# A change to a kernel

A Trainium2 kernel in raw Bass. Each change is traced through the code before it is run; then its result is given, and at the end why.

## The inputs

From the reference program:

~~~python
D_MODEL = 1024
BATCH = 1
SEQ = 512
DEPTH = 2
D_ATTN = 512
ATTN_HEADS = 4
ATTN_QK_DIM = 64
ATTN_V_DIM = 128
Q_BLOCK = 128
REL_BUCKETS = 32
REL_MAX_DISTANCE = 128
SUBLN_EPS = 1e-5
D_HYENA = 512
HYENA_ORDER = 2
HYENA_SHORT_CONV = 3
N_DIRS = 2
FILTER_BANDS = 16
FILTER_EMB = 2 * FILTER_BANDS + 1
FILTER_WIDTH = 64
FAST_DECAY_PCT = 0.3
SLOW_DECAY_PCT = 1.5
DECAY_TARGET = 1e-2
NORM_EPS = 1e-6
FILTER_CH = N_DIRS * HYENA_ORDER * D_HYENA
W_IN_COLS = 4 * D_ATTN + 4 * D_HYENA + 2 * D_MODEL
GDN_HEADS = 4
GDN_DK = 128
GDN_DV = 128
GDN_CHUNK = 64
CONV_K = 4
MLA_HEADS = 8
MLA_Q_LORA = 384
MLA_KV_LORA = 256
MLA_NOPE = 128
MLA_ROPE = 64
MLA_DV = 128
ROPE_THETA = 10000.0
LRU_WIDTH = 512
LRU_BLOCKS = 8
LRU_BW = LRU_WIDTH // LRU_BLOCKS
RG_C = 8.0
RMS_EPS = 1e-6
L2_EPS = 1e-6
GDN_WIDTH = GDN_HEADS * GDN_DV
MLA_WIDTH = MLA_HEADS * MLA_DV
MIX_WIDTH = GDN_WIDTH + MLA_WIDTH + LRU_WIDTH
MLA_QK = MLA_NOPE + MLA_ROPE
IN_WIDTH = sum(IN_SPLITS)
def setup_inputs(seed=0):
    out = dict(first_inputs(seed))
    for name, value in second_inputs(seed + 1).items():
        if name != "x":
            out[name + "_2"] = value
    return out
def setup_inputs(seed=0):
    import zlib
    import numpy as np
    out = dict(_drawn_inputs(seed))
    spreads = {}
    factors = {'conv_b': 6.359,
     'flt_b1': 3.507,
     'flt_b2': 2.712,
     'flt_freq': 8.0,
     'norm_gain_2': 8.0,
     'gdn_out_norm_2': 8.0,
     'mla_q_norm_2': 8.0,
     'mla_kv_norm_2': 8.0,
     'lru_conv_b_2': 4.9,
     'lru_b_r_2': 27.911,
     'lru_b_i_2': 8.0,
     'final_norm_2': 26.775}
    for name, (base, spread) in spreads.items():
        noise = np.random.default_rng([zlib.crc32(name.encode()), seed]).standard_normal(out[name].shape)
        drawn = base * np.exp(spread * noise) if base else spread * noise
        out[name] = __import__('jax').numpy.asarray(drawn.astype(out[name].dtype))
    for name, factor in factors.items():
        out[name] = (out[name] * factor).astype(out[name].dtype)
    return out
~~~

## The kernel

This version passes the check below. Parts that the changes do not touch are left out, as marked.

~~~python
import math
from contextlib import ExitStack
import numpy as np
import concourse.bass as bass
from concourse import mybir
ALU = mybir.AluOpType
ACT = mybir.ActivationFunctionType
AX = mybir.AxisListType
F32 = mybir.dt.float32
F32R = mybir.dt.float32r
P = 128
S = 512
D = 1024
KT = D // P
NT = S // P
DEPTH = 2
NCONST = 5
H = 4
# ... lines 19 to 22 left out
BUCKETS = 32
SPAN = (NT - 1) * P + S
# ... lines 25 to 29 left out
NC_ = S // CH
MH = 8
# ... lines 32 to 37 stand in the diff
TWO_PI = 2.0 * math.pi
PI_HI = float(np.float32(6.28125))
# ... lines 40 to 47 left out
def columns(parts):
    at, n = {}, 0
    for name, k in parts:
        at[name] = n
        n += k
    return at, n
COL_A, NCOL_A = columns([("pre", 8), ("post", 8), ("subln", 1), ("cw", 36), ("cb", 12), ("fb", 8)])
COL_B, NCOL_B = columns([("norm", 8), ("gw", 48), ("gout", 1), ("qn", 3), ("kvn", 2), ("lw", 16), ("lb", 4),
# ... lines 56 to 74 left out
def psum_plan():
    jobs = [("ss", "A0")] + [("bias", h, half) for h in range(H) for half in range(2)]
# ... lines 77 to 106 left out
    for l in range(DEPTH):
        jobs += [("ss", f"B{l}")] + [("lx", l, j) for j in range(4)] + [("gc", l, j) for j in range(4)]
        jobs += [("lg", l, j, gate) for j in range(4) for gate in range(2)]
        jobs += [("gc", l, j) for j in range(4, 8)] + [("gba", l)] + [("gc", l, j) for j in range(8, 12)]
        jobs += [("lz", l, j) for j in range(4)] + [("l2", l, 0), ("mq", l, 0), ("l2", l, 1), ("mq", l, 1), ("mq", l, 2)]
        jobs += [("lb", l, j) for j in range(8)] + [("gN", l)]
        jobs += [("gB", l, h, r) for h in range(H) for r in (1, 0)] + [("mkv", l, j) for j in range(3)]
# ... lines 114 to 120 stand in the diff
        for ck in range(NC_):
            jobs += [("vn", l, ck), ("qn", l, ck)] + ([("su", l, ck)] if ck < NC_ - 1 else []) + [("oc", l, ck)]
        jobs += [("kn", l, h) for h in range(MH)] + [("on", l)]
        jobs += [("vv", l, h) for h in range(MH)] + [("nb", l, h) for h in range(H)]
# ... lines 125 to 145 left out
def load_order():
    at = {job: n for n, job in enumerate(psum_plan())}
# ... lines 148 to 152 left out
    for l in range(DEPTH):
        todo += [(at["flt", l, 0, 3, 1] + 0.3, "filter weights", l), (at["u", l, 9] + 0.3, "park", l),
                 (at["iy", l, 0, 3] + 0.3, "unpark", l),
                 (at["iy", l, 1, 3] + 0.3, "bias", l), (at["os", l, H - 1] + 0.3, "x in", f"A{l}"),
                 (at["ps", l] + 0.3, "x out", f"A{l}"), (at["mo", l, MH - 1] + 0.4, "x in", f"B{l}")]
        if l:
            todo += [(at["os", l - 1, H - 1] + 0.4, "layer", l), (at["wo2", l - 1, KT - 1] + 0.3, "x out", f"B{l - 1}")]
    todo += [(at["ps", DEPTH - 1] + 0.2, "gate blocks", 0), (at["mo", 0, MH - 1] + 0.3, "gate blocks", 1)]
    return [what for _, *what in sorted(todo)]
# ... lines 162 to 168 stand in the diff
    "mlp_arg": (DEPTH, 3), "mlp_sb": (DEPTH, 3), "decay": (DEPTH, ORDERS, 4), "pq1": (DEPTH, ORDERS, 4),
    "hg": (DEPTH, ORDERS), "yeo": (DEPTH, ORDERS, 4), "z_out": (DEPTH, ORDERS, 4), "zh_used": (DEPTH, 4),
    "ga_sig": (DEPTH, 2), "gh_sig": (DEPTH, 2), "gated": (DEPTH, KT), "post_sq": (DEPTH, KT),
    "lx_mid": (DEPTH, 4), "lru_y": (DEPTH,), "loga": (DEPTH, 4), "la": (DEPTH, 4), "lt": (DEPTH, 4), "lv": (DEPTH, 4),
    "lsq": (DEPTH, 4), "lh": (DEPTH, 4), "ga_dt": (DEPTH,), "ga_y": (DEPTH,), "lz_used": (DEPTH, 4),
# ... lines 174 to 180 left out
def program(nc, t):
    ctx = ExitStack()
    with ctx:
        def sb(name, shape):
            return ctx.enter_context(nc.sbuf_tensor(name, shape, F32))
        def sem(name):
            return ctx.enter_context(nc.semaphore(name))
        h_hi = sb("h_hi", [P, KT, S])
        h_lo = sb("h_lo", [P, KT, S])
# ... lines 190 to 194 left out
        colA = sb("colA", [P, DEPTH, NCOL_A])
        colB = sb("colB", [P, DEPTH, NCOL_B])
        ones = sb("ones", [P, P])
        onecol = sb("onecol", [P, 2 * H])
        rs = sb("rs", [P, S])
        tmp = sb("tmp", [P, 2, S])
        small = sb("small", [P, 64])
        lamv = sb("lamv", [P, 4, 64])
# ... lines 203 to 213 stand in the diff
                at[name] = n
                n += size
            assert n <= ARENA, n
            return at
# ... lines 218 to 225 left out
        ra = region([("dft", 1280), ("idft", 1024), ("uc", 6144), ("q", 2048), ("k", 2048), ("v", 2048), ("za", 2048)])
# ... lines 227 to 244 left out
        biasT, za = view(rt, "bias", H, SPAN), view(ra, "za", 4, S)
        LG, WW, WT, oA = view(rt, "L", 2, 2, S), view(rt, "W", 2, S), view(rt, "WT", 2, 4, S), view(rt, "o", 4, S)
        PH = arena[:, ra["uc"] + 2048:ra["uc"] + 6144].rearrange("p (k s) -> p k s", k=KT)
        PA = arena[:, ra["q"]:ra["q"] + 4096].rearrange("p (k s) -> p k s", k=KT)
# ... lines 249 to 254 stand in the diff
                     ("kbe", 2048), ("XT", 2048), ("X", 2048), ("q", 2048), ("k", 2048), ("qg", 2048), ("at", 2048),
                     ("Pm", 2048), ("Mt", 2048), ("spare", 1536), ("gN", 64), ("egl", H * NC_)])
        oa, oc = view(rb, "oa", 4, S), view(rb, "oc", 4, S)
        cq, ckv, kr = view(rb, "mq", 3, S), view(rb, "mkv", 2, S), view(rb, "kr", S)
# ... lines 259 to 264 left out
        Pm, Mt = view(rb, "Pm", 4, H, P), view(rb, "Mt", 4, H, P)
# ... lines 266 to 272 left out
        gates = arena[0:H, rb["kbe"]:rb["kbe"] + 4 * S].rearrange("p (n s) -> p n s", n=4)
        tmp4 = arena[0:H, rb["Mt"]:rb["Mt"] + 2 * S].rearrange("p (n s) -> p n s", n=2)
        qr = view(rb, "v", 4, S)
        qn, kn = view({"qn": rb["lt"]}, "qn", MH, S), view({"kn": rb["XT"]}, "kn", MH, S)
        vn, PT = view({"vn": rb["q"]}, "vn", MH, S), view({"PT": rb["qg"]}, "PT", 2, 4, S)
        ob, pm = view({"ob": rb["Pm"]}, "ob", MH, S), view(rb, "spare", 3, S)
        zm, zg = qn, kn
        xs = {"A0": tiles8(HYENA), "A1": tiles8(HYENA), "B0": tiles8(HYENA), "B1": tiles8(rb["q"]), "F": tiles8(rb["q"])}
        hs = {"A0": tiles8(HYENA + KT * S), "B1": tiles8(rb["q"] + KT * S)}
# ... lines 282 to 288 stand in the diff
        neg = con[:, CON["neg"]:CON["neg"] + P]
        cosT = con[:, CON["cos"]:CON["cos"] + S]
# ... lines 291 to 306 left out
        const_in = sem("const_in")
# ... lines 308 to 323 left out
        def up(name, *index):
            raised[name] += 1
            assert raised[name] == count(name, *index), (name, index)
            return steps[name]
        def after(name, *index):
            return steps[name], count(name, *index)
        def bank(*job):
            return banks[PLACE[job][0]]
        def filled(*job):
            return bank_full[PLACE[job][0]]
# ... lines 334 to 337 left out
        def read(*job):
            return bank_read[PLACE[job][0]], PLACE[job][1]
        block = ctx.enter_context(nc.Block())
        @block.sync
        def _(sp):
            for half in range(2):
# ... lines 344 to 350 stand in the diff
                    if n >= 2:
# ... lines 352 to 420 left out
        def _(pe):
            mm = nc.tensor.matmul
# ... lines 423 to 478 left out
            for l in range(DEPTH):
# ... lines 480 to 496 left out
                def tile(g, j):
                    if g in SPLIT:
                        split_tile(g, l, j)
                        return
                    per, kt, src = {"pa": (2, 4, za), "ph": (2, 4, uc)}[g]
                    ps = take(g, l, j)
                    w = direct_w((g, l, j - j % per), kt)
                    for k in range(kt):
                        ins = mm(ps[:, 0:S], w[:, j % per, k, :], src[:, k, :], start=k == 0, stop=k == kt - 1)
                    ins.then_inc(filled(g, l, j), 1)
# ... lines 507 to 534 left out
                for o in range(ORDERS):
# ... lines 536 to 554 left out
                    for r in (0, 2, 1, 3):
                        pe.wait_ge(*after("yeo", l, o, (0, 2, 1, 3).index(r)))
                        for ct in range(4):
# ... lines 558 to 560 left out
                            if r == RES - 1:
                                ins.then_inc(filled("iy", l, o, ct), 1)
# ... lines 563 to 565 left out
                for h in range(H):
# ... lines 567 to 570 left out
                    ins.then_inc(filled("vt", l, h), 1)
                for j in range(2, 4):
                    tile("zh", j)
                def scores(h, i):
                    for cc in range(2):
                        ps = take("s", l, h, i, cc)
                        mm(ps[:, 0:S], qA[64 * cc:64 * cc + 64, h, i * P:(i + 1) * P],
                                    kA[64 * cc:64 * cc + 64, h, :], start=True, stop=True).then_inc(filled("s", l, h, i, cc), 1)
                def turn_w(h, i):
# ... lines 580 to 583 left out
                    ins.then_inc(filled("wt", l, h, i), 1)
                def values(h):
# ... lines 586 to 590 left out
                    ins.then_inc(filled("o", l, h), 1)
# ... lines 592 to 618 left out
            for l in range(DEPTH):
                ph = f"B{l}"
                column_sums(("ss", ph), [(hs[ph][:, k, :], ("sq", ph, k)) for k in range(KT)])
                def tile(g, j=None):
                    if g in SPLIT:
                        split_tile(*((g, l) if j is None else (g, l, j)))
                        return
                    per, kt, src = {"qn": (2, 3, cq), "qr": (2, 3, cq), "kn": (4, 2, ckv)}[g]
                    ps = take(g, l, j)
                    w = direct_w((g, l, j - j % per), kt)
# ... lines 629 to 634 stand in the diff
                        pe.wait_ge(*after(*waits[n]))
                        ins = mm(ps[0:H, 0:S], onecol[:, H - 1 - n:2 * H - 1 - n], src, start=n == 0, stop=n == H - 1)
                    ins.then_inc(filled(*job), 1)
# ... lines 638 to 642 left out
                for j in range(4):
                    for gate in range(2):
# ... lines 645 to 649 left out
                        ins.then_inc(filled("lg", l, j, gate), 1)
# ... lines 651 to 655 left out
                for j in range(4):
                    tile("lz", j)
                row_sums(("l2", l, 0), [l2sq[:, n, :] for n in range(H)], [("l2_sq", l, n) for n in range(H)])
                tile("mq", 0)
# ... lines 660 to 671 stand in the diff
                for tt in range(NT):
                    for r in range(4):
# ... lines 674 to 683 stand in the diff
                    pe.wait_ge(*read("lb", l, j))
                for kind, other in (("kk", kB), ("qk", qB)):
                    for tt in range(NT):
# ... lines 687 to 690 left out
                        ins.then_inc(filled(kind, l, tt), 1)
                def natural(kind, src):
                    for tt in range(NT):
# ... lines 694 to 696 left out
                        ins.then_inc(filled(kind, l, tt), 1)
                column_sums(("qs", l), [(cqs[:, j, :], ("cq_sq", l, j)) for j in range(3)])
                column_sums(("ks", l), [(l2sq[:, j, :], ("cq_sq", l, 3 + j)) for j in range(2)])
                for tt in range(NT):
                    ps = take("X0", l, tt)
                    pe.wait_ge(*after("XT0", l, tt))
                    for h in range(H):
# ... lines 704 to 713 stand in the diff
                        pe.wait_ge(*(read("dX", l, n - 1, tt) if n > 1 else read("X0", l, tt)))
# ... lines 715 to 720 stand in the diff
                        pe.wait_ge(*read("P", l, n, tt))
                        pe.wait_ge(*(read("dXT", l, n - 1, tt) if n > 1 else after("XT0", l, tt)))
# ... lines 723 to 725 left out
                        ins.then_inc(filled("dXT", l, n, tt), 1)
                        if n < len(LEVELS) - 1:
# ... lines 728 to 731 left out
                            ins.then_inc(filled("dX", l, n, tt), 1)
                tile("qr", 3)
                pe.wait_ge(*read("kN", l, NT - 1))
                pe.wait_ge(*read("vN", l, NT - 1))
                for tt in range(NT):
# ... lines 737 to 740 left out
                    ins.then_inc(filled("w", l, tt), 1)
# ... lines 742 to 744 left out
                    ins.then_inc(filled("u_", l, tt), 1)
# ... lines 746 to 748 left out
                for ck in range(NC_):
# ... lines 750 to 756 left out
                    ins.then_inc(filled("vn", l, ck), 1)
                    tile("qn", ck)
                    pe.wait_ge(*read("vn", l, ck))
                    if ck < NC_ - 1:
# ... lines 761 to 764 left out
                        ins.then_inc(filled("su", l, ck), 1)
# ... lines 766 to 771 left out
                    ins.then_inc(filled("oc", l, ck), 1)
# ... lines 773 to 776 left out
                for h in range(MH):
                    ps = take("vv", l, h)
                    w = direct_w(("vv", l, h - h % 4), 2)
                    for tt in range(NT):
                        for k in range(2):
                            ins = mm(ps[:, tt * P:(tt + 1) * P], ckv[:, k, tt * P:(tt + 1) * P], w[:, h % 4, k, :],
                                     start=k == 0, stop=k == 1)
                    ins.then_inc(filled("vv", l, h), 1)
                for h in range(H):
# ... lines 786 to 792 stand in the diff
                    ps = take("ms", l, h, i)
                    mm(ps[:, 0:n], qn[:, h, i * P:(i + 1) * P], kn[:, h, 0:n], start=True, stop=False)
                    mm(ps[:, 0:n], qr[off:off + ROPE, h // 2, i * P:(i + 1) * P], kr[off:off + ROPE, 0:n],
                                start=False, stop=True).then_inc(filled("ms", l, h, i), 1)
                def mturn(h, i):
# ... lines 798 to 801 left out
                    ins.then_inc(filled("mt", l, h, i), 1)
                def mvalues(h):
# ... lines 804 to 808 left out
                    ins.then_inc(filled("mo", l, h), 1)
# ... lines 810 to 835 left out
        def _(act):
            a = nc.scalar.activation
            steps_done = [0]
            def link(ins):
                steps_done[0] += 1
                ins.then_inc(act_step, 1)
                act.wait_ge(act_step, steps_done[0])
            act.dma_start(onehot, t["onehot"]).then_inc(bias_in, 16)
            act.dma_start(relb[:, :], t["rel_bias"]).then_inc(bias_in, 16)
            def split_weights(n):
                act.wait_ge(raw_in[n % 2], 16 * (n // 2 + 1))
                f = KT * width(split[n])
                a(w_hi[:, n % 2, 0:f].bitcast(F32R), wraw[:, n % 2, 0:f], ACT.Copy).then_inc(hi_done, 1)
            def await_split(*job):
                act.wait_ge(*full(*job))
                if SPLIT_AT[job] + 2 < len(split):
                    split_weights(SPLIT_AT[job] + 2)
            def parts_hi(ph, src, wait):
                for k in range(KT):
                    act.wait_ge(*wait(k))
                    a(h_hi[:, k, :].bitcast(F32R), src[:, k, :], ACT.Copy).then_inc(up("h_hi", PARTS[ph], k), 1)
            def squares(ph, x_done):
                for k in range(KT):
                    if ph in ("B1", "F"):
                        await_split("wo2", NORMS[ph] - 3, k)
                    act.wait_ge(*x_done(k))
                    a(hs[ph][:, k, :], xs[ph][:, k, :], ACT.Square).then_inc(up("sq", ph, k), 1)
                    act.wait_ge(*after("sq", ph, k))
# ... lines 864 to 867 left out
            act.wait_ge(*after("ones"))
# ... lines 869 to 871 left out
            for h in range(H):
                for half in range(2):
# ... lines 874 to 879 stand in the diff
                if l:
# ... lines 881 to 883 left out
                def keep(g, j):
                    dst = {"q": qA, "k": kA, "v": vA, "gh": PH, "ga": PA}[g]
                    await_split(g, l, j)
                    a(dst[:, j, :], bank(g, l, j)[:, 0:S], ACT.Copy, scale=0.125 if g == "q" else 1.0).then_inc(release(g, l, j), 1)
                    act.wait_ge(*read(g, l, j))
                def conv_mid(j):
                    await_split("u", l, j)
# ... lines 891 to 905 left out
                def filter_twos(turn):
                    if turn:
                        act.wait_ge(*after("hg", l, 0))
                    for part in range(2):
                        act.wait_ge(*full("fs", l, turn, 2 * part + 1))
                        a(tmp[:, part, :], bank("fs", l, turn, 2 * part + 1)[:, :], ACT.Copy).then_inc(release("fs", l, turn, 2 * part + 1), 1)
# ... lines 912 to 932 left out
                def signal_twos(o):
                    act.wait_ge(*after("hg", l, 1))
                    for n, (part, r) in enumerate(US_SUMS):
                        if r >= 2:
                            act.wait_ge(*full("us", l, o, n))
                            a(u23[:, part, r - 2, :], bank("us", l, o, n)[:, :], ACT.Copy).then_inc(release("us", l, o, n), 1)
# ... lines 939 to 946 left out
                def gate_a(h):
                    await_split("za", l, h)
                    a(za[:, h, :], bank("za", l, h)[:, 0:S], ACT.Silu).then_inc(release("za", l, h), 1)
                    act.wait_ge(*read("za", l, h))
                def gate_h(j):
                    await_split("zh", l, j)
# ... lines 953 to 1030 left out
                for j in range(KT):
                    await_split("wo", l, j)
                    a(PH[:, j, :], bank("wo", l, j)[:, 0:S], ACT.Copy).then_inc(release("wo", l, j), 1)
# ... lines 1034 to 1036 left out
            for l in range(DEPTH):
# ... lines 1038 to 1043 left out
                def keep(job, dst):
                    if job[0] in SPLIT:
                        await_split(*job)
                    else:
                        act.wait_ge(*full(*job))
                    a(dst, bank(*job)[:, 0:S], ACT.Copy).then_inc(release(*job), 1)
                    act.wait_ge(*read(*job))
                def conv_mid(j):
                    await_split("gc", l, j)
# ... lines 1053 to 1067 left out
                for j in range(4):
                    await_split("lx", l, j)
                    a(lu[:, j, :], bank("lx", l, j)[:, 0:S], ACT.Identity, scale=cb("lw", 12 + j),
                               bias=cb("lb", j)).then_inc(up("lx_mid", l, j), 1)
# ... lines 1072 to 1076 left out
                for j in range(4):
                    for gate, dst, bcol in ((0, lr, "br"), (1, li, "bi")):
                        act.wait_ge(*full("lg", l, j, gate))
                        a(dst[:, j, :], bank("lg", l, j, gate)[:, 0:S], ACT.Sigmoid, bias=cb(bcol, j)).then_inc(release("lg", l, j, gate), 1)
# ... lines 1081 to 1088 left out
                await_split("gba", l)
                link(a(gates[:, 0, :], bank("gba", l)[0:H, 0:S], ACT.Sigmoid))
                a(tmp4[:, 1, :], bank("gba", l)[32:32 + H, 0:S], ACT.Copy).then_inc(release("gba", l), 1)
# ... lines 1092 to 1096 left out
                a(small[0:H, 44:45], heads4[:, l, 0:1], ACT.Exp).then_inc(up("ga_y", l), 1)
                for j in range(4):
# ... lines 1099 to 1109 stand in the diff
                    if j == 3:
# ... lines 1111 to 1119 stand in the diff
                    a(l2sq[:, j % 4, :], gqkv(j), ACT.Square).then_inc(up("l2_sq", l, j), 1)
                row_root(("l2", l, 0), row_q, 1)
# ... lines 1122 to 1128 stand in the diff
                a(gates[:, 3, :], tmp4[:, 1, :], ACT.Exp).then_inc(up("exp_rest", l), 1)
                keep(("mq", l, 1), cq[:, 1, :])
                keep(("mq", l, 2), cq[:, 2, :])
                act.wait_ge(*full("gN", l))
                a(gN[:, :], bank("gN", l)[:, 0:64], ACT.Copy).then_inc(release("gN", l), 1)
                for h in range(H):
                    act.wait_ge(*full("gB", l, h, 1))
                    a(qg[:, h, :], bank("gB", l, h, 1)[:, 0:S], ACT.Exp).then_inc(up("egb", l, h), 1)
                for tt in range(NT):
                    act.wait_ge(*read("gB", l, H - 1, 1))
# ... lines 1139 to 1141 left out
                await_split("mkv", l, 2)
# ... lines 1143 to 1148 left out
                for tt in range(NT):
                    act.wait_ge(*full("X0", l, tt))
                    a(X[:, tt, :, :], bank("X0", l, tt)[:, :].rearrange("p (h i) -> p h i", h=H), ACT.Copy).then_inc(release("X0", l, tt), 1)
                    act.wait_ge(*read("X0", l, tt))
                def turn_queries(h):
                    act.wait_ge(*full("qr", l, h))
# ... lines 1155 to 1162 stand in the diff
                            act.wait_ge(*full("dX", l, n - 1, tt))
# ... lines 1164 to 1169 stand in the diff
                    a(wT[:, tt, :, :], bank("w", l, tt)[:, :].rearrange("p (h i) -> p h i", h=H), ACT.Copy).then_inc(release("w", l, tt), 1)
                    act.wait_ge(*read("w", l, tt))
                    act.wait_ge(*full("u_", l, tt))
                    a(uB[:, tt, :, :], bank("u_", l, tt)[:, :].rearrange("p (h i) -> p h i", h=H), ACT.Copy).then_inc(release("u_", l, tt), 1)
                    act.wait_ge(*read("u_", l, tt))
                for ck in range(NC_):
                    keep(("qn", l, ck), qn[:, ck, :])
                    act.wait_ge(*full("oc", l, ck))
                    a(oa[:, :, ck * CH:(ck + 1) * CH],
                               bank("oc", l, ck)[:, 0:H * CH].rearrange("p (h i) -> p h i", h=H), ACT.Copy).then_inc(release("oc", l, ck), 1)
# ... lines 1180 to 1197 left out
                def mkeep(h, i):
# ... lines 1199 to 1201 left out
                    a(PT[:, h % 2, 0:i + 1, i * P:(i + 1) * P],
                               bank("mt", l, h, i)[:, 0:(i + 1) * P].rearrange("p (k q) -> p k q", k=i + 1), ACT.Copy).then_inc(release("mt", l, h, i), 1)
                    act.wait_ge(*read("mt", l, h, i))
                def keep_values(h):
                    act.wait_ge(*full("mo", l, h))
                    a(ob[:, h, :], bank("mo", l, h)[:, 0:S], ACT.Copy).then_inc(release("mo", l, h), 1)
# ... lines 1208 to 1227 left out
        def _(dve):
            v = nc.vector
            steps_done = [0]
            def link(ins):
                steps_done[0] += 1
                ins.then_inc(dve_step, 1)
                dve.wait_ge(dve_step, steps_done[0])
# ... lines 1235 to 1239 left out
            v.memset(relw[:, :, :], 0.0).then_inc(up("ones",), 1)
            dve.wait_ge(*after("ones",))
            dve.wait_ge(const_in, 16 * NCONST)
            dve.wait_ge(bias_in, 32)
            for h in range(H):
                v.tensor_scalar(relw[:, h, :], relw[:, h, :], relb[:, h:h + 1], None, ALU.add).then_inc(up("relb", h), 1)
# ... lines 1246 to 1464 left out
            for l in range(DEPTH):
# ... lines 1466 to 1500 left out
                for j in range(4):
                    dve.wait_ge(*read("lg", l, j, 0))
# ... lines 1503 to 1511 left out
                    dve.wait_ge(*after("lv", l, j))
# ... lines 1513 to 1518 stand in the diff
                    dve.wait_ge(*after("lsq", l, j))
                    dve.wait_ge(*read("lg", l, j, 1))
                    link(v.tensor_tensor(li[:, j, :], li[:, j, :], lu[:, j, :], ALU.mult))
# ... lines 1522 to 1527 stand in the diff
                link(v.tensor_tensor(gates[:, 3, :], gates[:, 3, :], tmp4[:, 0, :], ALU.add))
                link(v.tensor_scalar(gates[:, 3, :], gates[:, 3, :], small[0:H, 44:45], -1.0, ALU.mult, ALU.mult))
                link(v.memset(tmp4[:, 1, :], 1.0))
                link(v.memset(tmp4[:, 1, 0:S:CH], 0.0))
                link(v.tensor_tensor_scan(gates[:, 1, :], tmp4[:, 1, :], gates[:, 3, :], 0.0, ALU.mult, ALU.add))
# ... lines 1533 to 1544 stand in the diff
                for j in range(8):
# ... lines 1546 to 1551 stand in the diff
                    n = (tt * 4 + r) * 4 + h
                    return gN[:, n:n + 1]
                for h in range(H):
                    dve.wait_ge(*after("egb", l, h))
                    for tt in range(NT):
                        ins = v.tensor_scalar(dtm[:, tt, h, :], bank("gB", l, h, 1)[:, tt * P:(tt + 1) * P],
                                                 gcol(tt, 1, h), 0.0, ALU.subtract, ALU.min)
                        if tt == NT - 1:
                            ins.then_inc(release("gB", l, h, 1), 1)
                            dve.wait_ge(*read("gB", l, h, 1))
# ... lines 1562 to 1566 left out
                for h in range(H):
                    dve.wait_ge(*full("gB", l, h, 0))
                    v.tensor_tensor(ltm[:, :, h, :], dtm[:, :, h, :], bank("gB", l, h, 0)[:, 0:S].rearrange("p (t i) -> p t i", t=NT), ALU.mult).then_inc(release("gB", l, h, 0), 1)
                    dve.wait_ge(*read("gB", l, h, 0))
# ... lines 1571 to 1578 left out
                v.tensor_tensor(kr[:, :], kr[:, :], tmp[:, 0, :], ALU.add).then_inc(up("kr", l), 1)
# ... lines 1580 to 1586 left out
                def second_level(tt):
                    v.tensor_tensor(Mt[:, tt, :, :], ltm[:, tt, :, :], bh(lvl(1)), ALU.mult).then_inc(up("Mt", l, tt), 1)
# ... lines 1589 to 1600 left out
                for tt in range(NT):
# ... lines 1602 to 1605 left out
                    v.tensor_tensor(XT[:, tt, :, :], bh(ident), Mt[:, tt, :, :], ALU.subtract).then_inc(up("XT0", l, tt), 1)
# ... lines 1607 to 1616 left out
                def rotate(h):
                    dve.wait_ge(*after("qr_rot", l, h))
                    v.tensor_tensor(qr[:, h, :], bank("qr", l, h)[:, 0:S], cosT, ALU.mult).then_inc(release("qr", l, h), 1)
                    link(v.tensor_tensor(tmp[:, h % 2, :], tmp[:, h % 2, :], sinT, ALU.mult))
                    dve.wait_ge(*read("qr", l, h))
                    v.tensor_tensor(qr[:, h, :], qr[:, h, :], tmp[:, h % 2, :], ALU.add).then_inc(up("qr_sb", l, h), 1)
# ... lines 1623 to 1630 stand in the diff
                        if not last:
                            dve.wait_ge(*full("dX", l, n, tt))
                        v.tensor_tensor(XT[:, tt, :, :], XT[:, tt, :, :], bank("dXT", l, n, tt)[:, :].rearrange("p (h i) -> p h i", h=H), ALU.subtract).then_inc(release("dXT", l, n, tt), 1)
                        dve.wait_ge(*read("dXT", l, n, tt))
# ... lines 1635 to 1640 stand in the diff
                        for j in range(3):
                            v.scalar_tensor_tensor(cq[:, j, :], cq[:, j, :], cb("qn", j), rs[:, :], ALU.mult, ALU.mult).then_inc(up("cq_norm", l, j), 1)
                            dve.wait_ge(*after("cq_norm", l, j))
# ... lines 1644 to 1654 left out
                for ck in range(NC_):
# ... lines 1656 to 1660 left out
                    v.tensor_tensor(vnew[part, tt % 2, :, :], uB[part, tt, :, :], bank("vn", l, ck)[part, :].rearrange("p (h i) -> p h i", h=H), ALU.subtract).then_inc(release("vn", l, ck), 1)
                    dve.wait_ge(*read("vn", l, ck))
                    if ck < NC_ - 1:
# ... lines 1664 to 1666 left out
                        for h in range(H):
# ... lines 1668 to 1671 left out
                                ins.then_inc(release("su", l, ck), 1)
                                dve.wait_ge(*read("su", l, ck))
# ... lines 1674 to 1680 stand in the diff
                                           ALU.mult, ALU.mult).then_inc(release("nb", l, h), 1)
                todo = [(h, i) for h in range(MH) for i in range(NT)]
# ... lines 1683 to 1704 left out
                for j in range(8):
                    dve.wait_ge(*after("z_silu", l, j // 4))
                    if j < 4:
                        dve.wait_ge(*read("nb", l, j))
# ... lines 1709 to 1724 left out
        def _(pool):
# ... lines 1726 to 1741 left out
            for n in range(len(split)):
# ... lines 1743 to 1747 left out
                if n in starts:
                    ph, src = starts[n]
                    for k in range(0, KT, 2):
                        pool.wait_ge(*after("h_hi", PARTS[ph], k))
                        nc.gpsimd.tensor_tensor(h_lo[:, k, :].bitcast(F32R), src[:, k, :], h_hi[:, k, :],
                                                ALU.subtract).then_inc(up("h_lo", PARTS[ph], k // 2), 1)
# ... lines 1754 to 1757 left out
def buckets():
    rel = np.arange(-(S - 1), S)
    nb = BUCKETS // 2
# ... lines 1761 to 1804 left out
def kernel(**inputs):
# ... lines 1806 to 1812 left out
        return np.stack([np.concatenate([cols(f(l)) for f in parts], 1) for l in range(DEPTH)], 1)
# ... lines 1814 to 1827 left out
    whole.update(pa=x["w_pa"], ph=x["w_ph"], wo=x["w_out"], qn=uq[..., :P].reshape(DEPTH, QL, -1),
                 qr=uq[..., P:].reshape(DEPTH, QL, -1), kn=ukv[..., :P].reshape(DEPTH, KVL, -1),
# ... lines 1830 to 1836 left out
    w_split = np.stack([chunk(job[0], job[1], job[2] if len(job) > 2 else 0,
                              rows=slice(D, 2 * D) if job[0] == "wo2" else slice(None)) for job in split])
    w_direct = np.stack([chunk(a[0], a[1], a[2], b[2] - a[2] + 1,
                               rows=slice(0, D) if a[0] == "wo2" else slice(None)) for a, b in direct])
    lru = np.zeros((DEPTH, P, 2, 4, ROPE), np.float32)
    for g, n in enumerate(("lru_w_r_2", "lru_w_i_2")):
# ... lines 1843 to 1851 stand in the diff
        "colA": table(lambda l: x["pre_norm"][l], lambda l: x["post_norm"][l], lambda l: x["subln"][l],
                       lambda l: x["conv_w"][l], lambda l: x["conv_b"][l], lambda l: x["flt_bias"][l]),
        "colB": table(lambda l: x["norm_gain_2"][l], lambda l: x["gdn_conv_w_2"][l], lambda l: x["gdn_out_norm_2"][l],
# ... lines 1855 to 1873 left out
    rows = nc.dram_tensor("bias_rows", (H, P, 1024), F32).ap()
# ... lines 1875 to 1879 left out
~~~

## The check

Each version is built for the chip and then run in the instruction-level simulator with its race detector on. The run must end, and the outputs must be finite and agree with the reference within bounds. A version can fail by a data race, a semaphore race, a deadlock, NaN or inf, wrong values, a read of memory that it has not written, or a refusal by the build. The simulator fills memory that was never written with NaN and refuses most reads of bytes that still belong to an earlier tile.

## Change 1, to the kernel above

~~~diff
--- before.py
+++ after.py
@@ -32,6 +32,7 @@
 QL, KVL = 384, 256
 ROPE = 64
 GATES = 32 + H
+PAIR = 32 + H
 LB = 8
 LAM_INIT = [0.8 - 0.6 * math.exp(-0.3 * l) for l in range(DEPTH)]
 LEVELS = [1, 2, 4, 8, 16, 32]
@@ -114,7 +115,7 @@
         jobs += [(g, l, tt) for g in ("kk", "qk") for tt in range(NT)]
         jobs += [("qs", l), ("ks", l)] + [("X0", l, tt) for tt in range(NT)]
         for n in range(1, len(LEVELS)):
-            jobs += ([("qr", l, n - 3)] if n >= 3 else []) + [("P", l, n, tt) for tt in range(NT)]
+            jobs += [("P", l, n, tt) for tt in range(NT)] + ([("qr", l, n - 3)] if n >= 3 else [])
             jobs += [(TURN_AT[n], l, tt) for tt in range(NT)] if n in TURN_AT else []
             jobs += [(g, l, n, tt) for tt in range(NT) for g in (("dXT", "dX") if n < len(LEVELS) - 1 else ("dXT",))]
         jobs += [("qr", l, 3)] + [(g, l, tt) for tt in range(NT) for g in ("w", "u_")]
@@ -162,7 +163,7 @@
 NORMS = {"A0": 0, "A1": 1, "B0": 2, "B1": 3, "F": 4}
 LV = len(LEVELS)
 STEPS = {
-    "ones": (), "relb": (H,), "sq": (5, KT), "h": (5, KT), "h_hi": (8, KT), "h_lo": (8, KT // 2), "h_lo_odd": (8, KT // 2),
+    "ones": (), "sel": (), "gc_rows": (DEPTH,), "beta_rows": (DEPTH,), "relb": (H,), "sq": (5, KT), "h": (5, KT), "h_hi": (8, KT), "h_lo": (8, KT // 2), "h_lo_odd": (8, KT // 2),
     "post": (DEPTH, KT), "x": (DEPTH, KT // 2), "x_odd": (DEPTH, KT // 2),
     "lam_sums": (DEPTH, 2), "lam_exp": (DEPTH,), "uc_mid": (DEPTH, 12),
     "lmax": (DEPTH, H, NT, 2), "exp": (DEPTH, H, NT, 2), "w": (DEPTH, H, NT), "o_sq": (DEPTH, H), "ya": (DEPTH, H),
@@ -203,11 +204,12 @@
         mlpw = sb("mlpw", [FW, 3, FW])
         mlpc = sb("mlpc", [FW, 4])
         heads4 = sb("heads4", [H, DEPTH, 2])
-        sel = sb("sel", [H, H * P])
+        sel = sb("sel", [PAIR, H * P])
         relb = sb("relb", [BUCKETS, H])
         banks = [ctx.enter_context(nc.psum_tensor(f"bank{i}", [P, 512], F32)) for i in range(8)]
         ARENA = 31488
-        arena = sb("arena", [P, ARENA])
+        with nc.sbuf_tensor("arena", [P, ARENA], F32) as arena:
+            pass
         def region(plan):
             at, n = {}, 0
             for name, size in plan:
@@ -249,6 +251,12 @@
         onehot = arena[0:BUCKETS, ra["q"]:ra["q"] + 1024]
         relw = arena[0:BUCKETS, ra["q"] + 1024:ra["q"] + 1536].rearrange("p (h n) -> p h n", h=H)
         wide = arena[:, ra["k"]:ra["k"] + H * 1024].rearrange("p (h n) -> p h n", h=H)
+        def typed(name, at, n):
+            if at > typed_to[0]:
+                sb(f"under_{name}", [P, at - typed_to[0]])
+            typed_to[0] = at + n
+            return sb(name, [P, n])
+        typed_to = [0]
         def tiles8(at):
             return arena[:, at:at + KT * S].rearrange("p (k s) -> p k s", k=KT)
         rb = region([("oa", 2048), ("oc", 2048), ("mq", 1536), ("mkv", 1024), ("kr", 512), ("v", 2048), ("lt", 2048),
@@ -282,7 +290,10 @@
         hs.update({"A1": hs["A0"], "B0": hs["A0"], "F": hs["B1"]})
         lu, lr, li, la, lbb = (view(rb, n, 4, S) for n in ("lt", "XT", "X", "qg", "at"))
         lw = arena[:, rb["spare"]:rb["spare"] + 512].rearrange("p (g j c) -> p g j c", g=2, j=4)
-        row_q, row_k = rs[0:H, :], tmp[0:H, 1, :]
+        row_q, row_k = rs[0:H, :], arena[0:H, rb["Mt"] + 2 * S:rb["Mt"] + 3 * S]
+        rows = typed("rows", rb["spare"], 3 * S)[0:PAIR, :].rearrange("p (n s) -> p n s", n=3)
+        rows_all = rows
+        sel_raw = arena[0:PAIR, ra["za"]:ra["za"] + H * P]
         gN, egl = view(rb, "gN", 64), view(rb, "egl", H, NC_)
         ident = con[:, CON["ident"]:CON["ident"] + P]
         incl = con[:, CON["incl"]:CON["incl"] + P]
@@ -344,7 +355,7 @@
                 k = slice(4 * half, 4 * half + 4)
                 sp.dma_start(xs["A0"][:, k, :], t["xT"].rearrange("(k p) s -> p k s", p=P)[:, k, :]).then_inc(x_first[half], 16)
             for dst, src in ((con[:, :], t["con"]),
-                             (colA[:, :, :], t["colA"]), (colB[:, :, :], t["colB"]), (sel[:, :], t["sel"]), (heads4[:, :, :], t["heads4"])):
+                             (colA[:, :, :], t["colA"]), (colB[:, :, :], t["colB"]), (sel_raw, t["sel"]), (heads4[:, :, :], t["heads4"])):
                 sp.dma_start(dst, src).then_inc(const_in, 16)
             for kind, n in load_order():
                 if kind == "split":
@@ -629,6 +640,9 @@
                     for k in range(kt):
                         ins = mm(ps[:, 0:S], w[:, j % per, k, :], src[:, k, :], start=k == 0, stop=k == kt - 1)
                     ins.then_inc(filled(g, l, j), 1)
+                def broadcast(ps, h, n):
+                    return mm(ps[:, 0:S], sel[:, h * P:(h + 1) * P].bitcast(F32R), rows[:, n, :].bitcast(F32R),
+                              start=True, stop=True)
                 def row_sums(job, srcs, waits):
                     ps = take(*job)
                     for n, src in enumerate(srcs):
@@ -660,12 +674,13 @@
                 row_sums(("l2", l, 1), [l2sq[:, n, :] for n in range(H)], [("l2_sq", l, H + n) for n in range(H)])
                 tile("mq", 1)
                 tile("mq", 2)
+                if l == 0:
+                    pe.wait_ge(*after("sel"))
                 for j in range(8):
                     ps = take("lb", l, j)
                     if j % 4 == 0:
                         pe.wait_ge(*after("l2_inv", l, j // 4))
-                    mm(ps[:, 0:S], sel[:, (j % 4) * P:(j % 4 + 1) * P], (row_q, row_k)[j // 4],
-                       start=True, stop=True).then_inc(filled("lb", l, j), 1)
+                    broadcast(ps, j % 4, j // 4).then_inc(filled("lb", l, j), 1)
                 ps = take("gN", l)
                 pe.wait_ge(*after("beta_decay", l))
                 pe.wait_ge(*after("exp_rest", l))
@@ -674,10 +689,12 @@
                         o_ = (tt * 4 + r) * 4
                         ins = nc.tensor.transpose(ps[:, o_:o_ + 4], gates[:, r, tt * P:(tt + 1) * P], ident[0:H, 0:H])
                 ins.then_inc(filled("gN", l), 1)
+                pe.wait_ge(*after("gc_rows", l))
+                pe.wait_ge(*after("beta_rows", l))
                 for h in range(H):
                     for r in (1, 0):
                         ps = take("gB", l, h, r)
-                        mm(ps[:, 0:S], sel[:, h * P:(h + 1) * P], gates[:, r, :], start=True, stop=True).then_inc(filled("gB", l, h, r), 1)
+                        broadcast(ps, h, 2 * r).then_inc(filled("gB", l, h, r), 1)
                 for j in range(3):
                     tile("mkv", j)
                 for j in range(8):
@@ -704,10 +721,6 @@
                         ins = nc.tensor.transpose(ps[:, h * P:(h + 1) * P], XT[:, tt, h, :], ident)
                     ins.then_inc(filled("X0", l, tt), 1)
                 for n in range(1, len(LEVELS)):
-                    if n >= 3:
-                        if n == 3:
-                            pe.wait_ge(*after("cq_norm", l, 2))
-                        tile("qr", n - 3)
                     for tt in range(NT):
                         ps = take("P", l, n, tt)
                         pe.wait_ge(*(after("Mt", l, tt) if n == 1 else after("Mt_next", l, n - 2, tt)))
@@ -715,6 +728,10 @@
                         for h in range(H):
                             ins = mm(ps[:, h * P:(h + 1) * P], Mt[:, tt, h, :], X[:, tt, h, :], start=True, stop=True)
                         ins.then_inc(filled("P", l, n, tt), 1)
+                    if n >= 3:
+                        if n == 3:
+                            pe.wait_ge(*after("cq_norm", l, 2))
+                        tile("qr", n - 3)
                     if n in TURN_AT:
                         natural(TURN_AT[n], {"kN": kB, "vN": vB}[TURN_AT[n]])
                     for tt in range(NT):
@@ -786,7 +803,7 @@
                     ps = take("nb", l, h)
                     if h == 0:
                         pe.wait_ge(*after("on_inv", l))
-                    mm(ps[:, 0:S], sel[:, h * P:(h + 1) * P], row_q, start=True, stop=True).then_inc(filled("nb", l, h), 1)
+                    broadcast(ps, h, 0).then_inc(filled("nb", l, h), 1)
                 def mscores(h, i):
                     n = (i + 1) * P
                     off = ROPE * (h % 2)
@@ -874,6 +891,8 @@
                     act.wait_ge(*full("bias", h, half))
                     a(wide[:, h, half * 512:half * 512 + 512], bank("bias", h, half)[:, :], ACT.Copy).then_inc(release("bias", h, half), 1)
             split_weights(1)
+            act.wait_ge(const_in, 16 * NCONST)
+            a(sel[:, :].bitcast(F32R), sel_raw, ACT.Copy).then_inc(up("sel"), 1)
             for l in range(DEPTH):
                 ph = f"A{l}"
                 ca = lambda name, n=0: colA[:, l, COL_A[name] + n:COL_A[name] + n + 1]
@@ -1099,11 +1118,10 @@
                     act.wait_ge(*after("lv", l, j))
                     a(lbb[:, j, :], lbb[:, j, :], ACT.Sqrt).then_inc(up("lsq", l, j), 1)
                 def silu_z(j):
-                    if j < 2:
-                        await_split("lz", l, j)
                     if j >= 2:
                         act.wait_ge(*after("lz_used", l, j - 2))
                     a(tmp[:, j % 2, :], bank("lz", l, j)[:, 0:S], ACT.Silu).then_inc(release("lz", l, j), 1)
+                await_split("lz", l, 0)
                 for j in range(12):
                     act.wait_ge(*read("gc", l, j))
                     a(gqkv(j), gqkv(j), ACT.Silu).then_inc(up("gc_sb", l, j), 1)
@@ -1111,9 +1129,10 @@
                         act.wait_ge(*after("gc_sb", l, 3))
                         for q in range(4):
                             a(l2sq[:, q, :], gqkv(q), ACT.Square).then_inc(up("l2_sq", l, q), 1)
+                    if j in (2, 9):
+                        await_split("lz", l, 1 if j == 2 else 2)
                     if j in (5, 8):
                         silu_z(j // 4 - 1)
-                await_split("lz", l, 2)
                 await_split("lz", l, 3)
                 act.wait_ge(*full("l2", l, 0))
                 for j in range(4, 8):
@@ -1122,7 +1141,6 @@
                 silu_z(2)
                 keep(("mq", l, 0), cq[:, 0, :])
                 silu_z(3)
-                act.wait_ge(*after("lz_used", l, 3))
                 row_root(("l2", l, 1), row_k, 1)
                 act.wait_ge(*after("decays", l))
                 a(tmp4[:, 0, :], gates[:, 1, :], ACT.Exp).then_inc(up("exp_gc", l), 1)
@@ -1155,8 +1173,6 @@
                     act.wait_ge(*((after("kr", l), after("ckv_norm", l, 1))[h] if h < 2 else after("qr_sb", l, h - 2)))
                     swap_halves(("qr", l, h), tmp[:, h % 2, :], "qr_rot", l, h)
                 for n in range(1, len(LEVELS)):
-                    if n >= 3:
-                        turn_queries(n - 3)
                     for tt in range(NT):
                         act.wait_ge(*full("P", l, n, tt))
                         if n > 1:
@@ -1164,6 +1180,8 @@
                         a(Pm[:, tt, :, :], bank("P", l, n, tt)[:, :].rearrange("p (h i) -> p h i", h=H),
                                    ACT.Copy).then_inc(release("P", l, n, tt), 1)
                         act.wait_ge(*read("P", l, n, tt))
+                    if n >= 3:
+                        turn_queries(n - 3)
                 turn_queries(3)
                 for tt in range(NT):
                     act.wait_ge(*full("w", l, tt))
@@ -1513,6 +1531,8 @@
                 dve.wait_ge(*read("gba", l))
                 v.tensor_scalar(tmp4[:, 0, :], tmp4[:, 1, :], heads4[:, l, 1:2], None, ALU.add).then_inc(up("ga_dt", l), 1)
                 dve.wait_ge(*after("ga_dt", l))
+                dve.wait_ge(*read("lg", l, 3, 1))
+                link(v.memset(rows_all, 0.0))
                 for j in range(8, 12):
                     conv(j)
                 for j in range(4):
@@ -1522,6 +1542,9 @@
                     link(v.tensor_tensor(lbb[:, j, :], lbb[:, j, :], li[:, j, :], ALU.mult))
                     v.tensor_tensor_scan(oc[:, j, :], la[:, j, :], lbb[:, j, :], 0.0, ALU.mult, ALU.add).then_inc(up("lh", l, j), 1)
                     dve.wait_ge(*after("lh", l, j))
+                def pair(n, row):
+                    link(v.tensor_copy(rows[0:H, n, :].bitcast(F32R), row))
+                    return v.tensor_tensor(rows[32:32 + H, n, :].bitcast(F32R), row, rows[0:H, n, :], ALU.subtract)
                 dve.wait_ge(*after("ga_y", l))
                 log1p_of(tmp4[:, 1, :], gates[:, 1, :], gates[:, 2, :], gates[:, 3, :])
                 link(v.tensor_scalar(tmp4[:, 0, :], tmp4[:, 0, :], 0.0, None, ALU.max))
@@ -1533,12 +1556,14 @@
                 gc3 = gates[:, 1, :].rearrange("p (c i) -> p c i", i=CH)
                 v.tensor_tensor(tmp4[:, 1, :].rearrange("p (c i) -> p c i", i=CH), gc3[:, :, CH - 1:CH].broadcast_to([H, NC_, CH]), gc3, ALU.subtract).then_inc(up("decays", l), 1)
                 dve.wait_ge(*after("decays", l))
+                pair(2, gates[:, 1, :]).then_inc(up("gc_rows", l), 1)
                 for j in range(4):
                     dve.wait_ge(*read("lz", l, j))
                     v.tensor_tensor(oc[:, j, :], oc[:, j, :], tmp[:, j % 2, :], ALU.mult).then_inc(up("lz_used", l, j), 1)
                 for n, row in enumerate((row_q, row_k)):
                     dve.wait_ge(*read("l2", l, n))
-                    v.reciprocal(row, row).then_inc(up("l2_inv", l, n), 1)
+                    link(v.reciprocal(row, row))
+                    pair(n, row).then_inc(up("l2_inv", l, n), 1)
                 dve.wait_ge(*after("exp_gc", l))
                 v.tensor_tensor(gates[:, 2, :], tmp4[:, 0, :], gates[:, 0, :], ALU.mult).then_inc(up("beta_decay", l), 1)
                 dve.wait_ge(*after("beta_decay", l))
@@ -1546,6 +1571,7 @@
                     dve.wait_ge(*full("lb", l, j))
                     v.scalar_tensor_tensor(gqkv(j), gqkv(j), P ** -0.5 if j < 4 else 1.0,
                                            bank("lb", l, j)[:, 0:S], ALU.mult, ALU.mult).then_inc(release("lb", l, j), 1)
+                pair(0, gates[:, 0, :]).then_inc(up("beta_rows", l), 1)
                 dve.wait_ge(*read("lb", l, 7))
                 dve.wait_ge(*read("gN", l))
                 def gcol(tt, r, h):
@@ -1623,8 +1649,6 @@
                 for n in range(1, len(LEVELS)):
                     if n in TURN_AT:
                         {"vN": values_in_rows, "kN": keys_in_rows}[TURN_AT[n]]()
-                    if n >= 3:
-                        rotate(n - 3)
                     for tt in range(NT):
                         last = n == len(LEVELS) - 1
                         dve.wait_ge(*full("dXT", l, n, tt))
@@ -1635,6 +1659,8 @@
                         if not last:
                             v.tensor_tensor(X[:, tt, :, :], X[:, tt, :, :], bank("dX", l, n, tt)[:, :].rearrange("p (h i) -> p h i", h=H), ALU.subtract).then_inc(release("dX", l, n, tt), 1)
                             dve.wait_ge(*read("dX", l, n, tt))
+                        if n >= 3 and tt == 1:
+                            rotate(n - 3)
                     if n == 1:
                         dve.wait_ge(*read("qs", l))
                         recip()
@@ -1674,7 +1700,9 @@
                             else:
                                 link(ins)
                 dve.wait_ge(*read("on", l))
-                v.reciprocal(row_q, row_q).then_inc(up("on_inv", l), 1)
+                link(v.reciprocal(row_q, row_q))
+                link(v.memset(rows_all[:, 0, :], 0.0))
+                pair(0, row_q).then_inc(up("on_inv", l), 1)
                 for h in range(H):
                     dve.wait_ge(*full("nb", l, h))
                     v.scalar_tensor_tensor(oa[:, h, :], oa[:, h, :], cb("gout"), bank("nb", l, h)[:, 0:S],
@@ -1843,9 +1871,9 @@
         lru[:, :, g] = x[n].reshape(DEPTH, 4, P, 64).transpose(0, 2, 1, 3)
     ztab, t = filter_positions()
     fwd, inv = transforms()
-    sel = np.zeros((H, H * P), np.float32)
+    sel = np.zeros((PAIR, H * P), np.float32)
     for h in range(H):
-        sel[h, h * P:(h + 1) * P] = 1.0
+        sel[h, h * P:(h + 1) * P] = sel[32 + h, h * P:(h + 1) * P] = 1.0
     arrays = {
         "xT": x["x"][0].T, "con": constants(t), "ztab": ztab, "dft": fwd, "idft": inv, "onehot": buckets(), "sel": sel,
         "rel_bias": x["rel_bias"],
~~~

### Trace

1. Hunks in order.
 - `PAIR = 36`.
 - In the plan, `qr` moves behind the four `P` jobs.
 - New steps: `sel`, `gc_rows`, `beta_rows`.
 - `sel` grows to [36, 512]. The arena is allocated and released, and `typed` allocates `under_rows` and `rows` over the same bytes.
 - `row_k` moves from `tmp` to Mt+1024. `rows` takes `spare` (3 x 512), `rows_all = rows`, and `sel_raw` sits in `za`.
 - The sel DMA now targets `sel_raw`.
 - `broadcast` is an F32R matmul, used for lb, gB and nb, with waits on sel, gc_rows and beta_rows.
 - PE runs P before qr.
 - ACT copies sel, moves the lz waits, drops the `lz_used` 3 wait and moves `turn_queries`.
 - DVE gains the `rows_all` memset, `pair` and its calls, moves `rotate` to tt == 1, and clears slot 0 before nb.
 - The host duplicates sel's rows at 32 to 35.

2. Arena offsets. The rb sizes give XT 13312, X 15360, q 17408, k 19456, qg 21504, at 23552, Pm 25600, Mt 27648, spare 29696, gN 31232, egl 31296, end 31328, under 31488. So `under_rows` is 29696 columns and `rows` covers 29696 to 31232, exactly `spare`. With `typed_to` at 0, `rows` lands on `spare` only if nothing else is allocated between the arena and these calls; the printed lines show nothing in between. `gN` and `egl` lie above `rows`, inside the old arena bytes, and no printed allocation follows.

3. `sel_raw`. The ra sizes put `za` at 14592 and `wide` at 10496 to 14592, so they do not overlap. The ACT copy waits `const_in` for 16 * NCONST (80), the full count of five DMAs, and writes all 36 rows of `sel`. Rows 4 to 31 come from the host's zeros. PE waits `after("sel")` at l == 0 before lb. The overlay with HYENA and rt lies in left-out lines. The next printed writer of `za` is `gate_a`, on ACT after this copy.

4. `lw` against `rows`. `lw` is the first 512 columns of spare. Could the memset hit weights still in use? `dve.wait_ge(*read("lg", l, 3, 1))` is raised by the ACT sigmoid that reads the last lg bank, so all lg matmuls have ended. `pm` shares the bytes later, but DVE raises `nb` release after each nb matmul, and the scores come after nb on PE. The layer 1 gate blocks load after `mo` 0.

5. `pair`. `rows[0:4, n]` gets the rounded value, then `rows[32:36, n]` gets row minus that; `link` stands between them. The two SBUF inputs both start in quadrant 0, so the mixed-quadrant hazard does not arise, and an output at partition 32 is a legal start. The contraction runs over 36 rows with the zeros between, giving hi + lo. Slot use: lb j // 4 takes slots 0 and 1; gB takes 2 * r, so r = 1 reads slot 2 (`gates` 1) and r = 0 reads slot 0 (`gates` 0). Slot 0 is rewritten for beta after DVE has waited `full("lb", l, 7)`; matmuls complete in program order on TensorE, as the Trainium skill's TensorE page states, so all lb reads are over. PE waits both new steps before gB.

6. `row_k` and the dropped wait. `row_k` was `tmp[0:H, 1]`, which needed `lz_used` 3. It is now Mt+1024 to Mt+1536, beyond `tmp4` (1024 columns). `Mt` itself is written after lb. The placement of `l2sq` is left out. The reason for the removed wait has gone.

7. lz waits. `await_split("lz", l, 0)` moves ahead of the gc loop. PE order is gc 8 to 11, then lz 0 to 3, and lz needs banks released by earlier gc jobs. DVE releases those with `conv` independently of this ACT loop as far as printed. lz 1 is awaited at j = 2 before `silu_z(1)` at j = 8; lz 2 at j = 9; lz 3 after the loop, before `silu_z(3)`.

8. P, qr, dXT. Plan and PE agree: P 0..3, qr, the turn jobs if any, dXT/dX pairs. ACT also runs P copies first. DVE rotates after dX of tt = 1. For n = 4 without turns, the eighth job after qr is dX 3, which comes after the rotate. For n = 5 only four dXT follow, then qr 3. For n = 3, does a turn block stand there? If it did, a plain rotation over 8 banks would put dX 1 at distance eight, needing qr's release while the rotate waits for dX 1. `TURN_AT` and the placement are left out, so this stays open and unproven.

9. Operand types. `broadcast` reads `rows[:, n, :].bitcast(F32R)`. Every printed producer feeding such an operand writes through `.bitcast(F32R)`: `w_hi`, `h_hi`, `h_lo`, `sel`, and both halves of `pair`. What of the rows 4 to 31? Their only writer is `link(v.memset(rows_all, 0.0))`, and at the end `v.memset(rows_all[:, 0, :], 0.0)`. `rows_all` is `rows`, the same tensor, typed F32 with no bitcast. So the F32R operand of lb, gB and nb has an F32 producer of its own name over exactly the bytes it reads.

10. What that means. `typed` exists to give `rows` a tensor separate from `arena`, whose other writers (`pm`, `lw`) are plain F32; this has a purpose only if the build examines, tensor by tensor, whether F32R operands were written rounded. Under such a check the two memsets are unrounded writers of `rows`. Numerically zero needs no rounding, so values are unaffected. The Trainium skill does not say what the build checks here.

11. Weighing. Ordering and values close on the printed lines: the riskiest overlay, `rows` on `lw`, is closed by the wait on `read("lg", l, 3, 1)`. The possible bank cycle of step 8 rests on unseen lines. The F32 memsets on `rows` are the one printed departure from the kernel's rounding discipline, on every schedule, and would be met first, at build. The forecast is a refusal by the build, held with moderate confidence since the check is inferred from the code's own construction.

Verdict before the run: the build refuses it (chance of passing: 36 in 100).

### Result

The version failed with a data race.

~~~text
RaceCondition: Single-core race (core 0)
READ(arena) without proper synchronization with prior op WRITE(arena) which is Activation instruction #597, but this READ is only synchronized with Activation instructions through #596.
Prior Instruction I-11805 : ACT Activation wait:S[bank_read3]>=54 out=[dt.float32@arena_set+19456:[[31488, 128], [1, 512]]] in=[dt.float32@arena_set+19456:[[31488, 128], [1, 512]], 0, 1, 0] func=ActivationFunctionType.Silu  update:S[gc_sb]++1
Current Instruction I-11829 : ACT Activation wait:S[bank_full0]>=56 out=[dt.float32@arena_set+25600:[[31488, 128], [1, 512]]] in=[dt.float32@arena_set+19456:[[31488, 128], [1, 512]], 0, 1, 0] func=ActivationFunctionType.Square  update:S[l2_sq]++1
~~~

## Trying a fix

Prior I-11805 is an in-place Silu at arena+19456, region k, likely gqkv(4), raising gc_sb. Current I-11829 is the Square of j = 4, reading those columns after full("l2", l, 0). PE needs only the four early squares there, hence synchronization through #596 and not #597. Formerly await_split("lz", l, 0) ran inside silu_z(0) at j = 5, so its split copy followed that Silu; full lz 2, awaited after the loop, needed that copy. The change awaits lz 0 before the loop and lz 1 at j = 2, so both copies precede Silu 4 and the incidental ordering is gone. The squares of j = 4 to 7 need their own wait: gc_sb 7, before their loop, covers all four, as gc_sb 3 does for the early squares.

~~~diff
--- before.py
+++ after.py
@@ -1136,4 +1136,5 @@
                 await_split("lz", l, 3)
                 act.wait_ge(*full("l2", l, 0))
+                act.wait_ge(*after("gc_sb", l, 7))
                 for j in range(4, 8):
                     a(l2sq[:, j % 4, :], gqkv(j), ACT.Square).then_inc(up("l2_sq", l, j), 1)
~~~

All twelve Silus are issued by ACT before the new wait, so it cannot deadlock. Its count covers the writes of gqkv(4) to gqkv(7); the increments of j = 8 to 11 follow the counted ones on the same engine. No total changes. Remaining risks are later: other ordering lost with the lz_used 3 wait, and the moved qr jobs with their left-out bank placement. The printed order looks sound there, which favours a pass. Chance of passing: 80 in 100.

The patched version passed the check.

The run confirms that the missing order was between the later Silus and the Squares; the patched version was not run on a chip. The patch cures the fault: the direct wait holds ACT until Silus 4 to 7 are done, and the patch keeps every line of the change. That "full lz 2 [...] needed that copy" rests on left-out split order and PE waits, so the try stated as fact what is likely.

## Why change 1 failed

The rule comes from the message: issue order between two ACT compute instructions does not count as synchronization, so the reader needs a wait that reaches the writer, or an explicit drain between them. In the passing kernel the protection was indirect, likely through the split copies that `await_split` issued inside `silu_z` and the later `lz` waits.

On a chip harm is unclear: several ACT instructions lie between the pair, and the Trainium skill's VectorE page warns of same-engine read-after-write.

The trace in hindsight. Step 7 went wrong. It followed the `lz` awaits only as bank and deadlock questions: "lz 1 is awaited at j = 2 before `silu_z(1)` at j = 8". It did not ask which later ACT reads relied on them. The printed `await_split` calls `split_weights(SPLIT_AT[job] + 2)`, so moving it moves ACT work. The squares of `range(4, 8)` had no `gc_sb` wait in front, unlike `after("gc_sb", l, 3)` for the first four.

Steps 10 and 11 made the F32 memsets of `rows`, which step 9 reads rightly, a build refusal, inferred from the purpose of `typed`. The failing version built and ran, and the patched version passes with both memsets. Step 11's "Ordering and values close on the printed lines" was false too, since the fault is one of ordering. The patched version keeps the job order of step 8 and its run ended, so the bank cycle left open there does not occur.

To carry over. When a wait that also issues work on its own engine is moved earlier, list the later reads on that engine that had been ordered only through that work, and check that a wait, direct or through another engine, still reaches each writer.
